# A change to a kernel

A Trainium2 kernel in Tile for eight cores. Each change is traced through the code before it is run; then its result is given, and at the end why.

## The inputs

From the reference program:

~~~python
D_MODEL = 1024
BATCH = 1
SEQ = 1024
DEPTH = 1
CHUNK = 64
Q_BLOCK = 128
EPS = 1e-6
MLSTM_HEADS = 4
MLSTM_HD = D_MODEL // MLSTM_HEADS
MLSTM_W = MLSTM_HEADS * MLSTM_HD
CONV_K = 4
DIFF_HEADS = 8
DIFF_HD = D_MODEL // (2 * DIFF_HEADS)
DIFF_W = DIFF_HEADS * 2 * DIFF_HD
RET_HEADS = 4
RET_HD = D_MODEL // RET_HEADS
RET_W = RET_HEADS * RET_HD
FFN_HIDDEN = -(-8 * D_MODEL // (3 * 256)) * 256
IN_SIZES = (MLSTM_W, MLSTM_W, MLSTM_W, MLSTM_W, MLSTM_HEADS, MLSTM_HEADS,
            DIFF_W, DIFF_W, DIFF_W,
            RET_W, RET_W, RET_W, RET_W,
            3 * D_MODEL)
N_IN = sum(IN_SIZES)
kernel_name = "hybrid_mlstm_diffattn_retention_block"
_drawn_inputs = setup_float32
def setup_float32(seed: int = 0) -> dict:
    key = jax.random.key(0)
    ks = jax.random.split(key, 16)
    f32 = jnp.float32
    def nrm(kk, shape, scale):
        return jax.random.normal(kk, shape, f32) * scale
    x = nrm(ks[0], (BATCH, SEQ, D_MODEL), 1.0)
    norm_gains = 1.0 + nrm(ks[1], (DEPTH, 4, D_MODEL), 0.05)
    w_in = nrm(ks[2], (DEPTH, D_MODEL, N_IN), D_MODEL ** -0.5)
    mlstm_conv = nrm(ks[3], (DEPTH, CONV_K, 2 * MLSTM_W), CONV_K ** -0.5)
    f_bias = jnp.broadcast_to(jnp.linspace(3.0, 6.0, MLSTM_HEADS, dtype=f32), (DEPTH, MLSTM_HEADS))
    i_bias = jnp.zeros((DEPTH, MLSTM_HEADS), f32)
    mlstm_gate_bias = jnp.stack([i_bias, f_bias], axis=1) + nrm(ks[4], (DEPTH, 2, MLSTM_HEADS), 0.1)
    diff_lambda = nrm(ks[5], (DEPTH, 4, DIFF_HD), 0.1)
    diff_subln = 1.0 + nrm(ks[6], (DEPTH, 2 * DIFF_HD), 0.05)
    w_mlstm_out = nrm(ks[7], (DEPTH, MLSTM_W, D_MODEL), MLSTM_W ** -0.5)
    w_diff_out = nrm(ks[8], (DEPTH, DIFF_W, D_MODEL), DIFF_W ** -0.5)
    w_ret_out = nrm(ks[9], (DEPTH, RET_W, D_MODEL), RET_W ** -0.5)
    w_out = nrm(ks[10], (DEPTH, D_MODEL, D_MODEL), D_MODEL ** -0.5)
    w_ffn_in = nrm(ks[11], (DEPTH, D_MODEL, 2 * FFN_HIDDEN), D_MODEL ** -0.5)
    w_ffn_out = nrm(ks[12], (DEPTH, FFN_HIDDEN, D_MODEL), FFN_HIDDEN ** -0.5)
    return {"x": x, "norm_gains": norm_gains, "w_in": w_in, "mlstm_conv": mlstm_conv,
            "mlstm_gate_bias": mlstm_gate_bias, "diff_lambda": diff_lambda,
            "diff_subln": diff_subln, "w_mlstm_out": w_mlstm_out, "w_diff_out": w_diff_out,
            "w_ret_out": w_ret_out, "w_out": w_out, "w_ffn_in": w_ffn_in,
            "w_ffn_out": w_ffn_out}
def setup_float32(seed=0):
    import zlib
    import numpy as np
    out = dict(_drawn_inputs(seed))
    spreads = {}
    factors = {}
    for name, (base, spread) in spreads.items():
        noise = np.random.default_rng([zlib.crc32(name.encode()), seed]).standard_normal(out[name].shape)
        drawn = base * np.exp(spread * noise) if base else spread * noise
        out[name] = __import__('jax').numpy.asarray(drawn.astype(out[name].dtype))
    for name, factor in factors.items():
        out[name] = (out[name] * factor).astype(out[name].dtype)
    return out
def setup_inputs():
    return {k: jnp.asarray(v).astype(jnp.bfloat16) for k, v in setup_float32(0).items()}
~~~

## The kernel

This version passes the check below.

~~~python
from contextlib import ExitStack
import ml_dtypes
import numpy as np
import concourse.bass as bass
from concourse import mybir
from concourse.kernels.custom_comms.mesh import tile_mesh_alltoall_device
from concourse.libnrt import PhysicalAddress
from concourse.replica_groups import get_dma_mask_from_physical, logical_to_physical_core_id
F32 = mybir.dt.float32
BF16 = mybir.dt.bfloat16
ALU = mybir.AluOpType
ACT = mybir.ActivationFunctionType
AX = mybir.AxisListType
D = 1024
S = 1024
P = 128
KB = D // P
NT = S // P
HID = 2816
EPS = 1e-6
GROUPS = [list(range(8))]
LAM_INIT = 0.2
NSC = 16
RT = 2.0 ** -6 / (256.0 * EPS) ** 0.5
def input_shard_spec():
    return {}
def _tables():
    sc = np.zeros((8, P, NSC), np.float32)
    for c in range(8):
        m = c < 4
        sc[c, :, 0] = 1.0 if m else 0.0
        sc[c, :, 1] = 0.0 if m else 1.0
        sc[c, :, 2] = 0.0 if m else 20.0
        sc[c, :, 3] = 0.0 if m else 8.0 * RT
        sc[c, :, 4] = 8.0 * RT if m else 0.0
        gam = 1.0 - 2.0 ** (-5.0 - (c - 4))
        sc[c, :, 5] = 0.0 if m else np.log(gam / (1.0 - gam))
        sc[c, :, 6] = 0.5 if m else 0.0
        sc[c, :, 7] = 0.0 if m else 0.5
        sc[c, :, 8] = -np.log(16.0)
        sc[c, :, 9] = 2.0 ** -6 if m else 0.0
        sc[c, :, 10] = np.log(2.0 ** -12)
    pos = np.arange(S)
    ka = np.zeros((8, 64, S), np.float32)
    qa = np.zeros((8, 64, S), np.float32)
    bd = np.zeros((8, 2, P, P), np.float32)
    q = np.arange(P)[:, None]
    k = np.arange(P)[None, :]
    for c in range(8):
        s = 2.0 ** -(c + 1)
        ka[c, 0] = s * (pos // P) * P
        ka[c, 1] = s * (pos % P)
        ka[c, 2] = 1.0
        ka[c, 3] = 1.0
        ka[c, 32] = 1.0
        qa[c, 0] = 1.0
        qa[c, 1] = 1.0
        qa[c, 2] = -s * (pos // P) * P
        qa[c, 3] = -s * (pos % P)
        cor = np.where(k > q, -2.0 * s * (k - q), 0.0)
        cor = np.where((k // 64) <= (q // 64), cor, -1e30)
        bd[c, 0] = cor
        bd[c, 1] = cor.T
    bf = ml_dtypes.bfloat16
    return sc, ka.astype(bf), qa.astype(bf), bd.astype(bf), np.eye(P).astype(bf)
def kernel(tc, ins, outs):
    nc = tc.nc
    with ExitStack() as es:
        _emit(tc, nc, ins, outs[0], es)
def _emit(tc, nc, ins, out, es):
    sc_np, ka_np, qa_np, bd_np, id_np = _tables()
    sc_d = nc.inline_tensor(sc_np)
    ka_d = nc.inline_tensor(ka_np)
    qa_d = nc.inline_tensor(qa_np)
    bd_d = nc.inline_tensor(bd_np)
    id_d = nc.inline_tensor(id_np)
    x = ins["x"][0]
    gains = ins["norm_gains"][0]
    w_in = ins["w_in"][0]
    conv = ins["mlstm_conv"][0]
    gbias = ins["mlstm_gate_bias"][0]
    dlam = ins["diff_lambda"][0]
    subln = ins["diff_subln"]
    w_outs = [ins["w_mlstm_out"][0], ins["w_diff_out"][0], ins["w_ret_out"][0]]
    w_out = ins["w_out"][0]
    w_f1 = ins["w_ffn_in"][0]
    w_f2 = ins["w_ffn_out"][0]
    pid = nc.partition_id()
    half = pid // 4
    head = pid % 4
    const = es.enter_context(tc.sbuf_pool(name="const", bufs=1))
    mem = es.enter_context(tc.sbuf_pool(name="mem", bufs=1))
    work = es.enter_context(tc.sbuf_pool(name="work", bufs=2))
    psum = es.enter_context(tc.psum_pool(name="psum", bufs=1))
    def at(kb, shape, dt, name):
        return mem.tile(shape, dt, name=name, offset=int(kb * 1024))
    turn = {"a": 0, "b": 0, "c": 0}
    def bank(kind, first, count, banks):
        n = turn[kind]
        turn[kind] += 1
        return psum.tile([P, 512 * banks], F32, name=f"ps{kind}{n}", offset=2048 * (first + n % count * banks))
    def big():
        return bank("a", 0, 2, 2)
    def single():
        return bank("c", 0, 4, 1)
    def small():
        return bank("b", 4, 4, 1)
    eng = mybir.EngineType
    es.enter_context(tc.manual_schedule(engines={eng.PE, eng.SP}))
    xts = []
    for t in range(NT):
        xt = at(131 + 2 * t, [P, D], BF16, f"x{t}")
        nc.sync.dma_start(out=xt[:], in_=x[t * P:(t + 1) * P, :])
        xts.append(xt)
    ident = const.tile([P, P], BF16, name="ident")
    nc.scalar.dma_start(out=ident[:], in_=id_d[:, :])
    gr = const.tile([32, P], BF16, name="gr")
    nc.scalar.dma_start(out=gr[:], in_=gains.rearrange("g (k p) -> (g k) p", p=P))
    def cols(dst, c0, n):
        nc.sync.dma_start(out=dst, in_=w_in[:, bass.ds(c0, n)].rearrange("(k p) n -> p k n", p=P))
    wdk = at(88.75, [P, KB, 2, P], BF16, "wdk")
    cols(wdk[:, :, 1, :], pid * 128 + 5128, 128)
    cols(wdk[:, :, 0, :], pid * 128 + 4104, 128)
    wqk = at(24, [P, KB, 2, 256], BF16, "wqk")
    lbase = pid * 256 + half * 6152
    cols(wqk[:, :, 1, :], lbase + 1024, 256)
    sc = const.tile([P, NSC], F32, name="sc")
    nc.sync.dma_start(out=sc[:], in_=sc_d[bass.ds(pid, 1), :, :].rearrange("o p n -> p (o n)"))
    cvr = const.tile([8, 256], BF16, name="cvr")
    nc.sync.dma_start(out=cvr[0:4, :], in_=conv[:, bass.ds(head * 256, 256)])
    nc.sync.dma_start(out=cvr[4:8, :], in_=conv[:, bass.ds(head * 256 + 1024, 256)])
    kaug = [at(92.75 + 2 * c, [P, S], BF16, f"kaug{c}") for c in range(2)]
    qaug = [at(96.75 + 2 * c, [P, S], BF16, f"qaug{c}") for c in range(2)]
    for c in range(2):
        lo = 64 if c == 0 else 0
        nc.sync.dma_start(out=kaug[c][lo:lo + 64, :], in_=ka_d[bass.ds(pid, 1), :, :].rearrange("o r s -> (o r) s"))
        nc.sync.dma_start(out=qaug[c][lo:lo + 64, :], in_=qa_d[bass.ds(pid, 1), :, :].rearrange("o r s -> (o r) s"))
    bd = const.tile([P, 2, P], BF16, name="bd")
    nc.sync.dma_start(out=bd[:], in_=bd_d[bass.ds(pid, 1), :, :, :].rearrange("o c p n -> p (o c) n"))
    cols(wqk[:, :, 0, :], lbase, 256)
    wvg = at(80.5, [P, KB, 516], BF16, "wvg")
    for i in range(3):
        cols(wvg[:, :, i * P:(i + 1) * P], pid * 128 + 11272 + 1024 * i, 128)
    cols(wvg[:, :, 384:512], pid * 128 + 6152, 128)
    wg = const.tile([P, KB, 8], BF16, name="wg")
    nc.sync.dma_start(out=wg[:], in_=w_in[:, 4096:4104].rearrange("(k p) n -> p k n", p=P))
    gbt = const.tile([P, 8], BF16, name="gbt")
    nc.sync.dma_start(out=gbt[:], in_=gbias.rearrange("a o -> (a o)").partition_broadcast(P))
    wvo = at(32, [P, KB, 2, 256], BF16, "wvo")
    cols(wvo[:, :, 0, :], lbase + 2048, 256)
    cols(wvo[:, :, 1, :], lbase + 3072, 256)
    lamt = const.tile([P, 4, 64], BF16, name="lamt")
    nc.sync.dma_start(out=lamt[:], in_=dlam.rearrange("a b -> (a b)").partition_broadcast(P))
    sub = const.tile([P, 1], BF16, name="sub")
    nc.sync.dma_start(out=sub[:], in_=subln.rearrange("o e -> e o"))
    slots = [0, 8, 16, 163, 24, 56, 64, 80.5, 32, 40, 48, 72, 155, 131, 139, 147]
    ring = []
    for b in (0, 2, 1):
        ring += [(w_outs[b], n * 512, 512) for n in range(2)]
    ring += [(w_out, n * 512, 512) for n in range(2)]
    for c0 in range(0, HID, 512):
        ring += [(w_f1, c0, min(512, HID - c0)), (w_f1, HID + c0, min(512, HID - c0))]
    nk2 = HID // P
    for k0 in range(0, nk2, 4):
        ring.append((None, k0, min(4, nk2 - k0)))
    wr = []
    def issue(upto):
        while len(wr) < min(upto, len(ring)):
            n = len(wr)
            w, c0, wd = ring[n]
            t = at(slots[n % len(slots)], [P, KB * 512], BF16, f"wr{n}")
            if w is None:
                v = t[:].rearrange("p (k n) -> p k n", n=1024)
                nc.sync.dma_start(out=v[:, 0:wd, :], in_=w_f2[c0 * P:(c0 + wd) * P, :].rearrange("(k p) n -> p k n", p=P))
            else:
                v = t[:].rearrange("p (k n) -> p k n", n=512)
                nc.sync.dma_start(out=v[:, :, 0:wd], in_=w[:, c0:c0 + wd].rearrange("(k p) n -> p k n", p=P))
            wr.append(v)
    used = [0]
    def done(n):
        used[0] += n
        if used[0] > 1:
            issue(len(slots) + used[0])
    issue(4)
    g1b = const.tile([P, D], BF16, name="g1b")
    nc.sync.dma_start(out=g1b[:], in_=gains[1, :].partition_broadcast(P))
    g3b = const.tile([P, D], BF16, name="g3b")
    nc.sync.dma_start(out=g3b[:], in_=gains[3, :].partition_broadcast(P))
    xo = const.tile([P, D], BF16, name="xo")
    nc.sync.dma_start(out=xo[:], in_=x[bass.ds(pid * P, P), :])
    mhalf = const.tile([P, 8], F32, name="mhalf")
    ones = const.tile([P, P], F32, name="ones")
    tri = const.tile([P, P], F32, name="tri")
    idf = const.tile([P, P], F32, name="idf")
    vd = at(100.75, [P, NT, 132], BF16, "vd")
    nm = at(102.875, [P, NT, P], BF16, "nm")
    gT = const.tile([P, 32], F32, name="gT")
    hT = at(40, [P, KB, S], BF16, "hT")
    ss = const.tile([P, NT], F32, name="ss")
    def rsqrt(dst, src, scale, eps_):
        n = src.shape[-1]
        nc.vector.tensor_scalar(dst, src, scale, eps_, ALU.mult, ALU.add)
        nc.gpsimd.tensor_tensor(dst, dst, mhalf[:, 0:n], ALU.pow)
    def sq(t, on_act):
        jk = at(56 + 2 * t, [P, D], BF16, f"junk{t}")
        if on_act:
            nc.scalar.activation(jk[:], xts[t][:], ACT.Square, accum_out=ss[:, t:t + 1])
        else:
            nc.vector.tensor_tensor_reduce(
                out=jk[:], in0=xts[t][:], in1=xts[t][:], scale=1.0, scalar=0.0,
                op0=ALU.mult, op1=ALU.add, accum_out=ss[:, t:t + 1])
    def scale_x(t, e):
        e.tensor_scalar(xts[t][:], xts[t][:], ss[:, t:t + 1], None, ALU.mult)
    def tr_x(g):
        for k in range(KB):
            ps = small()
            psb = ps[:].bitcast(BF16)
            for j in range(4):
                nc.tensor.transpose(psb[:, j * P:(j + 1) * P], xts[g * 4 + j][:, k * P:(k + 1) * P], ident[:])
            dst = hT[:, k, g * 512:(g + 1) * 512]
            if k % 2 == 1:
                nc.scalar.mul(dst, psb[:, 0:512], gT[:, k:k + 1])
            else:
                nc.vector.tensor_scalar(dst, psb[:, 0:512], gT[:, k:k + 1], None, ALU.mult)
    def proj_half(ps, w, n):
        for k in range(KB):
            nc.tensor.matmul(ps, w(k), hT[:, k, n * 512:(n + 1) * 512], start=(k == 0), stop=(k == KB - 1))
    def diff_qk(n, which):
        sl_ = slice(n * 512, (n + 1) * 512)
        ps = small()
        proj_half(ps[:], lambda k: wdk[:, k, which, :], n)
        if which == 1:
            nc.scalar.copy(kaug[0][0:64, sl_], ps[0:64, :])
            nc.vector.tensor_copy(kaug[1][64:128, sl_], ps[64:128, :])
        else:
            nc.scalar.mul(qaug[0][0:64, sl_], ps[0:64, :], 0.125)
            nc.vector.tensor_scalar(qaug[1][64:128, sl_], ps[64:128, :], 0.125, None, ALU.mult)
    def warm(n, w, r):
        ps = small()
        for _ in range(n):
            nc.tensor.matmul(ps[:, 0:512], w, r, start=True, stop=True)
    with tc.manual_schedule(engines={eng.Activation, eng.DVE, eng.Pool}):
        nc.gpsimd.memset(mhalf[:], -0.5)
        nc.gpsimd.memset(nm[:], 0.0)
        nc.gpsimd.memset(ones[:], 1.0)
        nc.gpsimd.memset(vd[:, :, 128:132], 1.0)
        nc.gpsimd.affine_select(out=tri[:], in_=ones[:], pattern=[[1, P]], compare_op=ALU.is_ge,
                                fill=0.0, base=0, channel_multiplier=-1)
        nc.gpsimd.tensor_copy(idf[:], ident[:])
        gps = small()
        gpsb = gps[:].bitcast(BF16)
        warm(5, nm[:, 0, :], nm[:, 0:4, :].rearrange("p a b -> p (a b)"))
        nc.tensor.transpose(gpsb[:, 0:32], gr[:], ident[0:32, 0:32])
        warm(14, nm[:, 0, :], nm[:, 0:4, :].rearrange("p a b -> p (a b)"))
        sq(0, True)
        sq(1, False)
        sq(2, True)
        sq(3, False)
        rsqrt(ss[:, 0:4], ss[:, 0:4], 1.0 / D, EPS)
        for t in range(4):
            scale_x(t, nc.vector)
        nc.vector.tensor_copy(gT[:], gpsb[:, 0:32])
        sq(4, True)
        sq(5, False)
        sq(6, True)
        sq(7, True)
        tr_x(0)
        rsqrt(ss[:, 4:8], ss[:, 4:8], 1.0 / D, EPS)
        for t in range(4, 8):
            scale_x(t, nc.vector)
        diff_qk(0, 1)
        diff_qk(0, 0)
        tr_x(1)
    gi = const.tile([P, NT, 2], F32, name="gi")
    bias = const.tile([P, 2], F32, name="bias")
    lf = const.tile([P, NT], F32, name="lf")
    lt = const.tile([P, NT], F32, name="lt")
    pre = const.tile([P, NT + 1], F32, name="pre")
    Fc = const.tile([P, NT], F32, name="Fc")
    uc = const.tile([P, NT], F32, name="uc")
    ub = const.tile([P, NT], F32, name="ub")
    mc = const.tile([P, NT], F32, name="mc")
    enm = const.tile([P, NT], F32, name="enm")
    c8 = const.tile([NT, P], F32, name="c8")
    pm = const.tile([P, NT + 1], F32, name="pm")
    tl = const.tile([P, NT], F32, name="tl")
    Mb = at(121, [P, S], F32, "Mb")
    one = ones[:, 0:1]
    nc.gpsimd.tensor_copy(wvg[:, :, 512:513], wg[:, :, bass.ds(head, 1)])
    nc.gpsimd.tensor_copy(wvg[:, :, 513:514], wg[:, :, bass.ds(head + 4, 1)])
    for i in range(2):
        nc.gpsimd.tensor_copy(bias[:, i:i + 1], gbt[:, bass.ds(head + 4 * i, 1)])
    nc.gpsimd.tensor_scalar(bias[:], bias[:], sc[:, 0:1], None, ALU.mult)
    nc.gpsimd.tensor_add(bias[:, 1:2], bias[:, 1:2], sc[:, 5:6])
    nc.gpsimd.memset(pre[:, 0:1], 0.0)
    nc.gpsimd.memset(pm[:, 0:1], 0.0)
    rows = {}
    def row_a():
        nc.vector.tensor_scalar(lf[:], gi[:, :, 1], sc[:, 0:1], bias[:, 1:2], ALU.mult, ALU.add)
        nc.scalar.activation(lt[:], lf[:], ACT.Abs)
        nc.scalar.activation(lt[:], lt[:], ACT.Exp, scale=-1.0)
        nc.scalar.activation(lt[:], lt[:], ACT.Ln, bias=1.0)
        nc.vector.scalar_tensor_tensor(out=lf[:], in0=lf[:], scalar=0.0, in1=lt[:], op0=ALU.min, op1=ALU.subtract)
        nc.vector.tensor_tensor_scan(out=pre[:, 1:NT + 1], data0=one.to_broadcast([P, NT]), data1=lf[:], initial=0.0,
                                     op0=ALU.mult, op1=ALU.add)
        nc.vector.tensor_scalar(uc[:], gi[:, :, 0], sc[:, 0:1], bias[:, 0:1], ALU.mult, ALU.add)
    def row_b():
        ps = small()
        nc.tensor.matmul(ps[:, 0:NT], tri[:], lf[:], start=True, stop=False)
        nc.tensor.matmul(ps[:, 0:NT], ones[:], pre[:, 0:NT], start=False, stop=True)
        nc.vector.tensor_sub(uc[:], uc[:], ps[:, 0:NT])
        nc.vector.tensor_copy(Fc[:], ps[:, 0:NT])
    def row_c():
        ps = small()
        nc.tensor.matmul(ps[0:NT, 0:P], uc[:], idf[:], start=True, stop=True)
        nc.vector.tensor_tensor_scan(out=c8[:], data0=one[0:NT].to_broadcast([NT, P]), data1=ps[0:NT, 0:P], initial=0.0,
                                     op0=ALU.mult, op1=ALU.max)
        nc.vector.tensor_scalar(ub[:], uc[:], -float(np.log(16.0)), None, ALU.add)
    def row_d():
        mb = [small(), small()]
        for j in range(NT):
            nc.tensor.matmul(mb[j // 4][:, j % 4 * P:(j % 4 + 1) * P], idf[0:NT, j:j + 1].to_broadcast([NT, P]), c8[:], start=True, stop=True)
        ps = small()
        nc.tensor.matmul(ps[:, 0:NT], c8[:], idf[0:NT, 0:NT], start=True, stop=True)
        mv = [m[:].rearrange("p (j n) -> p j n", n=P) for m in mb]
        for n in range(2):
            nc.vector.tensor_copy(tl[:, n * 4:n * 4 + 4], mv[n][:, :, P - 1])
        nc.vector.tensor_tensor_scan(out=pm[:, 1:NT + 1], data0=tl[:], data1=tl[:], initial=0.0, op0=ALU.max, op1=ALU.max)
        for n in range(2):
            nc.vector.tensor_tensor(Mb[:, n * 512:(n + 1) * 512].rearrange("p (j n) -> p j n", n=P), mv[n],
                                    pm[:, n * 4:n * 4 + 4].unsqueeze(2).to_broadcast([P, 4, P]), ALU.max)
        nc.vector.tensor_tensor(mc[:], ps[:, 0:NT], pm[:, 0:NT], ALU.max)
        nc.vector.tensor_add(mc[:], mc[:], Fc[:])
        nc.scalar.activation(enm[:], mc[:], ACT.Exp, scale=-2.0, bias=sc[:, 10:11])
    taps = const.tile([P, 2, 2, 4], F32, name="taps")
    cps = small()
    cpsb = cps[:].bitcast(BF16)
    for h in range(2):
        nc.tensor.transpose(cpsb[:, h * 8:(h + 1) * 8], cvr[:, h * P:(h + 1) * P], ident[0:8, 0:8])
    nc.vector.tensor_scalar(taps[:].rearrange("p a b c -> p (a b c)"), cpsb[:, 0:16], sc[:, 6:7], None, ALU.mult)
    nc.vector.tensor_scalar(taps[:, :, :, 3], taps[:, :, :, 3], sc[:, 7:8], None, ALU.add)
    lp = const.tile([P, 2, 64], F32, name="lp")
    nc.gpsimd.tensor_mul(lp[:], lamt[:, 0:4:2, :], lamt[:, 1:4:2, :])
    ls = const.tile([P, 2], F32, name="ls")
    nc.vector.reduce_sum(ls[:], lp[:], AX.X)
    nc.scalar.activation(ls[:], ls[:], ACT.Exp)
    nlam = const.tile([P, 1], F32, name="nlam")
    nc.vector.tensor_scalar(nlam[:], ls[:, 1:2], ls[:, 0:1], -LAM_INIT, ALU.subtract, ALU.add)
    sub8 = const.tile([P, 1], F32, name="sub8")
    nc.vector.tensor_scalar(sub8[:], sub[:], 1.0 - LAM_INIT, None, ALU.mult)
    lin = {}
    def lin_qk(b, h):
        raw = at(72 + 2.25 * h, [P, S + 4], BF16, f"raw{b}{h}")
        nc.gpsimd.memset(raw[:, 0:4], 0.0)
        acc = at(56 + 4 * h, [P, S], F32, f"acc{b}{h}")
        for n in range(2):
            ps = small()
            proj_half(ps[:], lambda k: wqk[:, k, b, h * P:(h + 1) * P], n)
            nc.scalar.copy(raw[:, 4 + n * 512:516 + n * 512], ps[:])
            nc.scalar.mul(acc[:, n * 512:(n + 1) * 512], ps[:], taps[:, h, b, 3:4])
        for j in range(3):
            nc.vector.scalar_tensor_tensor(out=acc[:], in0=raw[:, j + 1:j + 1 + S], scalar=taps[:, h, b, j:j + 1],
                                           in1=acc[:], op0=ALU.mult, op1=ALU.add)
        lin[b, h] = acc
    def lin_act(b, h):
        acc = lin[b, h]
        th = at(64 + 4 * h, [P, S], F32, f"th{b}{h}")
        nc.scalar.activation(th[:], acc[:], ACT.Tanh, scale=sc[:, 0:1], bias=sc[:, 2:3])
        dst = at(104.875 + 4 * b + 2 * h, [P, S], BF16, f"lin{b}{h}")
        nc.vector.scalar_tensor_tensor(out=dst[:], in0=th[:], scalar=1.0, in1=acc[:], op0=ALU.add, op1=ALU.mult)
        lin[b, h] = dst
    tgs = at(156, [P, NT, 384], BF16, "tgs")
    def vd_gates(t):
        pg, pv = small(), small()
        for k in range(KB):
            h = hT[:, k, t * P:(t + 1) * P]
            nc.tensor.matmul(pg[:, 0:384], h, wvg[:, k, 0:384], start=(k == 0), stop=(k == KB - 1))
            nc.tensor.matmul(pv[:, 0:130], h, wvg[:, k, 384:514], start=(k == 0), stop=(k == KB - 1))
        nc.vector.tensor_copy(vd[:, t, 0:P], pv[:, 0:128])
        nc.vector.tensor_copy(gi[:, t, :], pv[:, 128:130])
        nc.scalar.activation(tgs[:, t, :], pg[:, 0:384], ACT.Tanh, scale=0.5)
    vl = at(112.875, [P, NT, 260], BF16, "vl")
    nc.vector.tensor_copy(vl[:, :, 256:257], sc[:, 9:10].to_broadcast([P, NT, 1]))
    og = at(117, [P, NT, 256], BF16, "og")
    vops = {}
    def lin_vo_half(t, g):
        if g == 0:
            vops[t] = small()
        ps = vops[t]
        for k in range(g * 4, g * 4 + 4):
            nc.tensor.matmul(ps[:], hT[:, k, t * P:(t + 1) * P], wvo[:, k, :, :].rearrange("p a b -> p (a b)"),
                             start=(k == 0), stop=(k == KB - 1))
        if g == 0:
            return
        nc.scalar.copy(vl[:, t, 0:256], ps[:, 0:256])
        tz = at(76.5 + t % 2, [P, 256], F32, f"tz{t}")
        nc.scalar.activation(tz[:], ps[:, 256:512], ACT.Tanh, scale=0.5)
        zz = at(78.5 + t % 2, [P, 256], F32, f"zz{t}")
        nc.vector.tensor_scalar(zz[:], ps[:, 256:512], sc[:, 3:4], sc[:, 4:5], ALU.mult, ALU.add)
        nc.vector.scalar_tensor_tensor(out=og[:, t, :], in0=tz[:], scalar=1.0, in1=zz[:], op0=ALU.add, op1=ALU.mult)
    mrow = [96, 32]
    def row_max(i, c):
        ps = big()
        w = (i + 1) * P
        for n in range(0, w, 512):
            e = min(n + 512, w)
            last = e == w
            nc.tensor.matmul(ps[:, n:e], qaug[c][:, i * P:(i + 1) * P], kaug[c][:, n:e], start=True, stop=not last)
            if last:
                nc.tensor.matmul(ps[:, i * P:w], ident[:], bd[:, 0, :], start=False, stop=True)
        nc.vector.tensor_reduce(nm[:, i, mrow[c]:mrow[c] + 1], ps[:, 0:w], AX.X, ALU.max, negate=True)
    def max_rows(g):
        ps = small()
        for j in range(4):
            nc.tensor.matmul(ps[:, j * P:(j + 1) * P], nm[:, g * 4 + j, :], ident[:], start=True, stop=True)
        nc.vector.tensor_copy(qaug[0][96:97, g * 512:(g + 1) * 512], ps[96:97, :])
        nc.scalar.copy(qaug[1][32:33, g * 512:(g + 1) * 512], ps[32:33, :])
    def chunks(j):
        a = j * P
        r = []
        while a < S:
            e = min(S, (a // 512 + 1) * 512)
            r.append((a, e))
            a = e
        return r
    poff = [0.25 * sum(NT - i for i in range(j)) for j in range(NT)]
    pd = [[None] * NT, [None] * NT]
    pl = [None] * NT
    def diff_scores(j, c):
        ps = big()
        for a, e in chunks(j):
            first = a == j * P
            nc.tensor.matmul(ps[:, a:e], kaug[c][:, j * P:(j + 1) * P], qaug[c][:, a:e], start=True, stop=not first)
            if first:
                nc.tensor.matmul(ps[:, a:a + P], ident[:], bd[:, 1, :], start=False, stop=True)
        pd[c][j] = at(131 + 9 * c + poff[j], [P, S - j * P], BF16, f"pd{c}_{j}")
        nc.scalar.activation(pd[c][j][:], ps[:, j * P:S], ACT.Exp)
    def lin_scores(j):
        ps = big()
        for a, e in chunks(j):
            for h in range(2):
                nc.tensor.matmul(ps[:, a:e], lin[1, h][:, j * P:(j + 1) * P], lin[0, h][:, a:e], start=(h == 0), stop=(h == 1))
        wt = at(158 + 2 * (j % 2), [P, S], BF16, f"wt{j}")
        dg = work.tile([P, P], F32, name="dg")
        nc.vector.tensor_scalar(dg[:], Mb[:, j * P:(j + 1) * P], uc[:, j:j + 1], 0.0, ALU.subtract, ALU.max)
        nc.scalar.activation(dg[:], dg[:], ACT.Exp, scale=-1.0, bias=sc[:, 8:9])
        nc.gpsimd.affine_select(out=wt[:, j * P:(j + 1) * P], in_=dg[:], pattern=[[1, P]], compare_op=ALU.is_ge,
                                fill=0.0, base=0, channel_multiplier=-1)
        if j < NT - 1:
            nc.scalar.activation(wt[:, (j + 1) * P:S], Mb[:, (j + 1) * P:S], ACT.Exp, scale=-1.0, bias=ub[:, j:j + 1])
        pl[j] = at(149 + poff[j], [P, S - j * P], BF16, f"pl{j}")
        nc.vector.tensor_mul(pl[j][:], ps[:, j * P:S], wt[:, j * P:S])
    sd = at(125, [P, NT, P], BF16, "sd")
    oa = at(88.75, [P, NT, P], F32, "oa")
    so_d = const.tile([P, NT], F32, name="so_d")
    dparts = {}
    def diff_values(i):
        ps = single()
        for c in range(2):
            for j in range(i + 1):
                nc.tensor.matmul(ps[:, c * 256:c * 256 + 129], pd[c][j][:, (i - j) * P:(i - j + 1) * P], vd[:, j, 0:129],
                                 start=(j == 0), stop=(j == i))
        rr = work.tile([P, 2], F32, name=f"rr{i % 2}")
        nc.vector.reciprocal(rr[:], ps[:, 0:512].rearrange("p (c n) -> p c n", c=2)[:, :, 128])
        o1 = work.tile([P, P], F32, name=f"o1{i % 2}")
        nc.vector.tensor_scalar(rr[:, 1:2], rr[:, 1:2], nlam[:], None, ALU.mult)
        nc.scalar.mul(o1[:], ps[:, 256:384], rr[:, 1:2])
        dparts[i] = (ps, rr, o1)
    def diff_fin(i):
        ps, rr, o1 = dparts[i]
        nc.vector.scalar_tensor_tensor(out=oa[:, i, :], in0=ps[:, 0:128], scalar=rr[:, 0:1], in1=o1[:], op0=ALU.mult, op1=ALU.add)
        jk = work.tile([P, P], BF16, name="jk2")
        nc.scalar.activation(jk[:], oa[:, i, :], ACT.Square, accum_out=so_d[:, i:i + 1])
    hds = [None] * 4
    def diff_norm(g):
        s2 = slice(g * 2, g * 2 + 2)
        rsqrt(so_d[:, s2], so_d[:, s2], 1.0 / P, EPS)
    def diff_scale(g):
        hd = work.tile([P, 2, P], BF16, name=f"hd{g % 2}")
        for d in range(2):
            nc.scalar.mul(hd[:, d, :], oa[:, g * 2 + d, :], so_d[:, g * 2 + d:g * 2 + d + 1])
        hds[g] = hd
    def diff_transpose(g):
        tp = single()
        tpb = tp[:].bitcast(BF16)
        for j in range(2):
            nc.tensor.transpose(tpb[:, j * P:(j + 1) * P], hds[g][:, j, :], ident[:])
        nc.vector.tensor_scalar(sd[:, g * 2:g * 2 + 2, :].rearrange("p a b -> p (a b)"), tpb[:, 0:256], sub8[:], None, ALU.mult)
    sl = at(127, [P, NT, 256], BF16, "sl")
    hms = [None] * NT
    parts = {}
    def lin_values(i):
        ps = small()
        for j in range(i + 1):
            nc.tensor.matmul(ps[:, 0:257], pl[j][:, (i - j) * P:(i - j + 1) * P], vl[:, j, 0:257],
                             start=(j == 0), stop=(j == i))
        dn = work.tile([P, 1], F32, name="dn")
        nc.vector.tensor_scalar(dn[:], ps[:, 256:257], ps[:, 256:257], enm[:, i:i + 1], ALU.mult, ALU.max)
        jk = work.tile([P, 256], BF16, name="jk3")
        so = work.tile([P, 1], F32, name=f"so2{i % 2}")
        nc.scalar.activation(jk[:], ps[:, 0:256], ACT.Square, scale=RT, accum_out=so[:])
        nc.gpsimd.tensor_add(so[:], so[:], dn[:])
        nc.gpsimd.tensor_tensor(so[:], so[:], mhalf[:, 0:1], ALU.pow)
        parts[i] = (ps, so)
    def lin_fin(i):
        ps, so = parts[i]
        hm = const.tile([P, 256], BF16, name=f"hm{i % 4}")
        nc.vector.scalar_tensor_tensor(out=hm[:], in0=ps[:, 0:256], scalar=so[:], in1=og[:, i, :], op0=ALU.mult, op1=ALU.mult)
        hms[i] = hm
    def lin_transpose(i):
        tp = single()
        tpb = tp[:].bitcast(BF16)
        for d in range(2):
            for h in range(2):
                o = (d * 2 + h) * P
                nc.tensor.transpose(tpb[:, o:o + P], hms[i + d][:, h * P:(h + 1) * P], ident[:])
        nc.scalar.copy(sl[:, i:i + 2, :].rearrange("p a b -> p (a b)"), tpb[:, 0:512])
    rd = const.tile([P, 8, P], BF16, name="rd")
    rl = const.tile([P, 8, 256], BF16, name="rl")
    tgr = const.tile([P, 8, 384], BF16, name="tgr")
    gate = const.tile([1, 8], BF16, name="gate")
    if True:
        diff_qk(1, 1)
        diff_qk(1, 0)
        lin_qk(1, 0)
        vd_gates(0)
        lin_act(1, 0)
        row_max(0, 0)
        vd_gates(1)
        row_max(0, 1)
        lin_qk(1, 1)
        row_max(1, 0)
        vd_gates(2)
        lin_act(1, 1)
        row_max(1, 1)
        vd_gates(3)
        row_max(2, 0)
        row_max(2, 1)
        lin_qk(0, 0)
        row_max(3, 0)
        vd_gates(4)
        lin_act(0, 0)
        row_max(3, 1)
        vd_gates(5)
        row_max(4, 0)
        lin_qk(0, 1)
        issue(5)
        max_rows(0)
        row_max(4, 1)
        vd_gates(6)
        lin_act(0, 1)
        row_max(5, 0)
        vd_gates(7)
        row_a()
        tile_mesh_alltoall_device(tc, tgr[:], tgs[:], replica_groups=GROUPS)
        issue(8)
        row_max(5, 1)
        lin_vo_half(0, 0)
        row_max(6, 0)
        lin_vo_half(0, 1)
        row_max(6, 1)
        lin_vo_half(1, 0)
        row_max(7, 0)
        lin_vo_half(1, 1)
        row_max(7, 1)
        row_b()
        lin_vo_half(2, 0)
        max_rows(1)
        lin_vo_half(2, 1)
        row_c()
        lin_vo_half(3, 0)
        diff_scores(0, 0)
        row_d()
        lin_vo_half(3, 1)
        diff_scores(0, 1)
        for t in range(4, 8):
            lin_scores(2 * (t - 4))
            lin_vo_half(t, 0)
            diff_scores(t - 3, 0)
            diff_scores(t - 3, 1)
            lin_vo_half(t, 1)
            lin_scores(2 * (t - 4) + 1)
        issue(12)
        hs = ExitStack()
        heads = hs.enter_context(tc.collective(replica_groups=GROUPS, shared_outs=[rl[:], rd[:]], sems=2))
        A2A = "R P S F -> S P R F"
        hs.enter_context(tc.manual_schedule(engines={eng.Activation, eng.DVE, eng.Pool}))
        lin_values(0)
        diff_scores(5, 0)
        diff_scores(5, 1)
        lin_values(1)
        diff_scores(6, 0)
        diff_scores(6, 1)
        lin_values(2)
        lin_fin(0)
        diff_scores(7, 0)
        diff_scores(7, 1)
        lin_values(3)
        lin_fin(1)
        diff_values(0)
        lin_values(4)
        lin_fin(2)
        lin_transpose(0)
        diff_fin(0)
        lin_values(5)
        lin_fin(3)
        diff_values(1)
        lin_values(6)
        lin_fin(4)
        diff_fin(1)
        lin_transpose(2)
        lin_values(7)
        lin_fin(5)
        diff_values(2)
        lin_transpose(4)
        lin_fin(6)
        diff_fin(2)
        diff_values(3)
        lin_fin(7)
        lin_transpose(6)
        heads.remote_dma_broadcast_einops(rl[:], sl[:], remote_sem=heads.sems[0], rearrange=A2A)
        diff_norm(0)
        diff_values(4)
        diff_fin(3)
        diff_norm(1)
        diff_scale(0)
        diff_fin(4)
        diff_values(5)
        diff_transpose(0)
        diff_scale(1)
        diff_fin(5)
        diff_norm(2)
        diff_values(6)
        diff_transpose(1)
        diff_fin(6)
        diff_values(7)
        diff_scale(2)
        diff_fin(7)
        diff_transpose(2)
        diff_norm(3)
        heads.wait_inc(heads.sems[0], 16, acquire=[rl[:]])
        nc.sync.dma_start(out=gate[:], in_=rl[0:1, 0, 0:8])
        issue(13)
        diff_scale(3)
        yb = at(92.75, [P, 3, D], BF16, "yb")
        yT = at(98.75, [P, KB, P], BF16, "yT")
        def branch(b, lhs, w0, between=None):
            for n in range(2):
                w = wr[w0 + n]
                ps = small()
                for k in range(KB):
                    if between and (n, k) == (1, 3):
                        between()
                    nc.tensor.matmul(ps[:], lhs(k), w[:, k, :], start=(k == 0), stop=(k == KB - 1))
                done(1)
                nc.vector.scalar_tensor_tensor(
                    out=yb[:, b, n * 512:(n + 1) * 512].rearrange("p (c n) -> p c n", n=P),
                    in0=tgr[:, n * 4:n * 4 + 4, b * P:(b + 1) * P], scalar=1.0,
                    in1=ps[:].rearrange("p (c n) -> p c n", n=P), op0=ALU.add, op1=ALU.mult)
        def diff_end():
            diff_transpose(3)
            heads.remote_dma_broadcast_einops(rd[:], sd[:], remote_sem=heads.sems[1], rearrange=A2A)
            heads.wait_inc(heads.sems[1], 16, acquire=[rd[:]])
            nc.sync.dma_start(out=gate[:], in_=rd[0:1, 0, 0:8])
        branch(0, lambda k: rl[:, k // 2, (k % 2) * P:(k % 2 + 1) * P], 0, diff_end)
        hs.close()
        branch(2, lambda k: rl[:, 4 + k // 2, (k % 2) * P:(k % 2 + 1) * P], 2)
        branch(1, lambda k: rd[:, k, :], 4)
        for n in range(2):
            ps = small()
            for kk in range(4):
                k = n * 4 + kk
                for m, b in enumerate((0, 2, 1)):
                    nc.tensor.matmul(ps[:, kk * P:(kk + 1) * P], yb[:, b, k * P:(k + 1) * P], ident[:], start=(m == 0), stop=(m == 2))
            f = nc.scalar.mul if n == 0 else nc.vector.tensor_scalar_mul
            f(yT[:, n * 4:(n + 1) * 4, :].rearrange("p a b -> p (a b)"), ps[:], 0.5)
        njk = [0]
        def sumsq(dst, src, eng):
            njk[0] += 1
            jk = at(100.75 + njk[0] % 4, [P, 512], BF16, f"jks{njk[0]}")[:, 0:src.shape[-1]]
            if eng == 0:
                nc.scalar.activation(jk, src, ACT.Square, accum_out=dst)
            else:
                nc.vector.tensor_tensor_reduce(out=jk, in0=src, in1=src, scale=1.0, scalar=0.0, op0=ALU.mult, op1=ALU.add, accum_out=dst)
        def rstd(parts, name):
            r = work.tile([P, 1], F32, name=name)
            nc.vector.tensor_scalar(r[:], parts[:, 0:1], 1.0 / D, EPS, ALU.mult, ALU.add)
            for i in range(1, parts.shape[-1]):
                nc.vector.tensor_scalar(r[:], parts[:, i:i + 1], 1.0 / D, r[:], ALU.mult, ALU.add)
            nc.gpsimd.tensor_tensor(r[:], r[:], mhalf[:, 0:1], ALU.pow)
            return r
        x1 = at(104.875, [P, D], F32, "x1o")
        h2T = at(110.875, [P, KB, P], BF16, "h2To")
        yg = at(118.5, [P, D], BF16, "ygo")
        dr = at(120.5, [P, P], BF16, "dr")
        s1 = work.tile([P, 2], F32, name="s1")
        s2 = work.tile([P, 2], F32, name="s2")
        yps = []
        for n in range(2):
            w = wr[6 + n]
            ps = small()
            yps.append(ps)
            for k in range(KB):
                nc.tensor.matmul(ps[:], yT[:, k, :], w[:, k, :], start=(k == 0), stop=(k == KB - 1))
            done(1)
            sumsq(s1[:, n:n + 1], ps[:], 0)
            nc.vector.tensor_mul(yg[:, n * 512:(n + 1) * 512], ps[:], g1b[:, n * 512:(n + 1) * 512])
        r1 = rstd(s1, "r1")
        nc.vector.tensor_scalar(dr[:], ident[:], r1[:], None, ALU.mult)
        xps = [small(), small()]
        for k in range(KB):
            nc.tensor.matmul(xps[k // 4][:, k % 4 * P:(k % 4 + 1) * P], xo[:, k * P:(k + 1) * P], ident[:], start=(k % 4 == 0), stop=False,
                             skip_group_check=True)
        warm(5, ident[:], g1b[:, 0:512])
        for n in range(2):
            for kk in range(4):
                k = n * 4 + kk
                nc.tensor.matmul(xps[n][:, kk * P:(kk + 1) * P], yg[:, k * P:(k + 1) * P], dr[:], start=False, stop=(kk == 3),
                                 skip_group_check=True)
            psb = xps[n]
            for kk in range(4):
                k = n * 4 + kk
                if kk % 2 == 0:
                    nc.scalar.mul(h2T[:, k, :], psb[:, kk * P:(kk + 1) * P], gT[:, 16 + k:17 + k])
                else:
                    nc.vector.tensor_scalar(h2T[:, k, :], psb[:, kk * P:(kk + 1) * P], gT[:, 16 + k:17 + k], None, ALU.mult)
        for n in range(2):
            c = slice(n * 512, (n + 1) * 512)
            nc.vector.scalar_tensor_tensor(out=x1[:, c], in0=yg[:, c], scalar=r1[:], in1=xo[:, c], op0=ALU.mult, op1=ALU.add)
            sumsq(s2[:, n:n + 1], x1[:, c], 0)
        r2 = rstd(s2, "r2")
        r2h = work.tile([P, 1], F32, name="r2h")
        nc.vector.tensor_scalar(r2h[:], r2[:], 0.5, None, ALU.mult)
        r2q = work.tile([P, 1], F32, name="r2q")
        nc.vector.tensor_mul(r2q[:], r2h[:], r2[:])
        fT = at(112.875, [P, nk2, P], BF16, "fTo")
        pend = []
        def ffn_transpose():
            f, k0, nb = pend.pop(0)
            tp = small()
            tpb = tp[:].bitcast(BF16)
            for j in range(nb):
                nc.tensor.transpose(tpb[:, j * P:(j + 1) * P], f[:, j * P:(j + 1) * P], ident[:])
            nc.scalar.copy(fT[:, k0:k0 + nb, :].rearrange("p a b -> p (a b)"), tpb[:, 0:nb * P])
        c0 = 0
        while c0 < HID:
            n = min(512, HID - c0)
            ib_ = c0 // 512
            wa, wu = wr[8 + 2 * ib_], wr[9 + 2 * ib_]
            ps = big()
            if c0 == 0:
                warm(3, ident[:], g1b[:, 0:512])
            for k in range(KB):
                nc.tensor.matmul(ps[:, 0:n], h2T[:, k, :], wa[:, k, 0:n], start=(k == 0), stop=(k == KB - 1))
            for k in range(KB):
                if k == 4 and pend:
                    ffn_transpose()
                nc.tensor.matmul(ps[:, 512:512 + n], h2T[:, k, :], wu[:, k, 0:n], start=(k == 0), stop=(k == KB - 1))
            done(2)
            th = at(124.5 + 2 * (ib_ % 2), [P, 512], F32, f"fth{ib_}")
            nc.scalar.activation(th[:, 0:n], ps[:, 0:n], ACT.Tanh, scale=r2h[:])
            nc.vector.scalar_tensor_tensor(out=th[:, 0:n], in0=th[:, 0:n], scalar=1.0, in1=ps[:, 0:n], op0=ALU.add, op1=ALU.mult)
            f = at(128.5 + ib_ % 2, [P, 512], BF16, f"ff{ib_}")
            nc.vector.scalar_tensor_tensor(out=f[:, 0:n], in0=th[:, 0:n], scalar=r2q[:], in1=ps[:, 512:512 + n], op0=ALU.mult, op1=ALU.mult)
            pend.append((f, c0 // P, n // P))
            c0 += n
        w2 = wr[20:26]
        res = at(122.5, [P, D], BF16, "reso")
        s3 = work.tile([P, 3], F32, name="s3")
        fg = at(92.75, [P, D], F32, "fgo")
        cuts = [(0, 512), (512, 768), (768, 1024)]
        ffps = [small() for _ in cuts]
        def f2(n, k0, k1):
            a, e = cuts[n]
            for k in range(k0, k1):
                nc.tensor.matmul(ffps[n][:, 0:e - a], fT[:, k, :], w2[k // 4][:, k % 4, a:e], start=(k == 0), stop=(k == nk2 - 1))
        f2(0, 0, 8)
        if len(pend) > 1:
            ffn_transpose()
        f2(0, 8, 20)
        f2(1, 0, 8)
        ffn_transpose()
        f2(1, 8, 16)
        f2(0, 20, nk2)
        f2(1, 16, nk2)
        f2(2, 0, nk2)
        def scaled(n):
            a, e = cuts[n]
            nc.vector.tensor_mul(fg[:, a:e], ffps[n][:, 0:e - a], g3b[:, a:e])
        for n, (a, e) in enumerate(cuts):
            sumsq(s3[:, n:n + 1], ffps[n][:, 0:e - a], 0)
            if n < 2:
                scaled(n)
        r3 = rstd(s3, "r3")
        scaled(2)
        for n in range(2):
            c = slice(n * 512, (n + 1) * 512)
            nc.vector.scalar_tensor_tensor(out=res[:, c], in0=fg[:, c], scalar=r3[:], in1=x1[:, c], op0=ALU.mult, op1=ALU.add)
    halves = [slice(n * 512, (n + 1) * 512) for n in range(2)]
    every = [[at(2 * r + n, [P, 512], BF16, f"every{r}{n}") for n in range(2)] for r in range(7)]
    order = (1, 2, 4, 5, 6, 3, 7)
    with tc.collective(replica_groups=GROUPS, shared_outs=[e[:] for ee in every for e in ee], sems=14) as cc:
        for arm in tc.SwitchCoreId([eng.Pool]):
            rank = arm.logical % 8
            first = arm.logical - rank
            core = [logical_to_physical_core_id(first + r, arm.node_id_4, trn_type="TRN2") for r in range(8)]
            assert core[rank] == arm.pa.phys, (core, rank, arm.pa.phys)
            mask = [get_dma_mask_from_physical(core[r], core[0]) for r in range(8)]
            if rank == 0:
                cc.wait_entry_barrier(synchronizes=[e[:] for ee in every for e in ee])
                for n in range(2):
                    for r in order:
                        cc.wait_inc(cc.sems[2 * r - 2 + n], mask[r].bit_count(), acquire=[every[r - 1][n][:]])
            else:
                to = PhysicalAddress.from_phys(core[0], node_id=arm.node_id_4)
                for n in range(2):
                    cc.remote_dma(every[rank - 1][n][:], res[:, halves[n]], remote_sem=cc.sems[2 * rank - 2 + n], pid=to.pnc,
                                  routing_id=to.rid, dma_engine_mask=mask[rank])
    with tc.If(pid == 0):
        for n in range(2):
            nc.sync.dma_start(out=out[0, 0:P, halves[n]], in_=res[:, halves[n]])
            for i, r in enumerate(order):
                e = nc.scalar if i % 2 == 0 else nc.sync
                e.dma_start(out=out[0, r * P:(r + 1) * P, halves[n]], in_=every[r - 1][n][:])
~~~

## The check

Each version is built for the chip and then run in the instruction-level simulator with its race detector on. The run must end, and the outputs must be finite and agree with the reference within bounds. A version can fail by a data race, a semaphore race, a deadlock, NaN or inf, wrong values, a read of memory that it has not written, or a refusal by the build. The simulator fills memory that was never written with NaN and refuses most reads of bytes that still belong to an earlier tile. Tile gives a tile its slot at its first write; tiles of one tag take their slots in the order in which the code first writes them, while other ready work may be reordered; a deadlock over slots is found when the kernel is built. The race detector takes semaphore waits and drains, with what follows from them, as order. Queue order serves between TensorE's matmuls and transposes, except in the row-tile case below; on another engine it does not order a compute instruction's write after an earlier compute instruction's read, whatever the distance. It also counts as data races, when nothing orders them, two engines on one PSUM bank and 32-partition quadrant, reads included; two matmuls from different row tiles of one tiling mode into one bank and quadrant; and two Pool instructions in which different Q7 cores both read or both write the same 16 partitions, the cores being counted from each operand's start partition. A wait on an engine's compute instruction covers its earlier compute instructions. Most reads of SBUF or PSUM bytes last written under another tensor's name are refused, padding included.

## Change 1, to the kernel above

~~~diff
--- before.py
+++ after.py
@@ -574,14 +574,18 @@
         lin_vo_half(3, 1)
         diff_scores(0, 1)
         for t in range(4, 8):
-            lin_scores(2 * (t - 4))
             lin_vo_half(t, 0)
             diff_scores(t - 3, 0)
             diff_scores(t - 3, 1)
+            if t > 4:
+                lin_scores(2 * (t - 5))
             lin_vo_half(t, 1)
-            lin_scores(2 * (t - 4) + 1)
+            if t > 4:
+                lin_scores(2 * (t - 5) + 1)
         issue(12)
         hs = ExitStack()
+        lin_scores(6)
+        lin_scores(7)
         heads = hs.enter_context(tc.collective(replica_groups=GROUPS, shared_outs=[rl[:], rd[:]], sems=2))
         A2A = "R P S F -> S P R F"
         hs.enter_context(tc.manual_schedule(engines={eng.Activation, eng.DVE, eng.Pool}))
@@ -617,26 +621,25 @@
         diff_fin(2)
         diff_values(3)
         lin_fin(7)
+        diff_values(4)
         lin_transpose(6)
         heads.remote_dma_broadcast_einops(rl[:], sl[:], remote_sem=heads.sems[0], rearrange=A2A)
         diff_norm(0)
-        diff_values(4)
         diff_fin(3)
         diff_norm(1)
         diff_scale(0)
         diff_fin(4)
         diff_values(5)
-        diff_transpose(0)
         diff_scale(1)
         diff_fin(5)
         diff_norm(2)
         diff_values(6)
-        diff_transpose(1)
+        diff_transpose(0)
         diff_fin(6)
         diff_values(7)
+        diff_transpose(1)
         diff_scale(2)
         diff_fin(7)
-        diff_transpose(2)
         diff_norm(3)
         heads.wait_inc(heads.sems[0], 16, acquire=[rl[:]])
         nc.sync.dma_start(out=gate[:], in_=rl[0:1, 0, 0:8])
@@ -649,16 +652,18 @@
                 w = wr[w0 + n]
                 ps = small()
                 for k in range(KB):
-                    if between and (n, k) == (1, 3):
-                        between()
+                    if between and k == 3:
+                        between(n)
                     nc.tensor.matmul(ps[:], lhs(k), w[:, k, :], start=(k == 0), stop=(k == KB - 1))
                 done(1)
                 nc.vector.scalar_tensor_tensor(
                     out=yb[:, b, n * 512:(n + 1) * 512].rearrange("p (c n) -> p c n", n=P),
                     in0=tgr[:, n * 4:n * 4 + 4, b * P:(b + 1) * P], scalar=1.0,
                     in1=ps[:].rearrange("p (c n) -> p c n", n=P), op0=ALU.add, op1=ALU.mult)
-        def diff_end():
-            diff_transpose(3)
+        def diff_end(n):
+            diff_transpose(2 + n)
+            if n == 0:
+                return
             heads.remote_dma_broadcast_einops(rd[:], sd[:], remote_sem=heads.sems[1], rearrange=A2A)
             heads.wait_inc(heads.sems[1], 16, acquire=[rd[:]])
             nc.sync.dma_start(out=gate[:], in_=rd[0:1, 0, 0:8])
@@ -696,6 +701,8 @@
         s1 = work.tile([P, 2], F32, name="s1")
         s2 = work.tile([P, 2], F32, name="s2")
         yps = []
+        order = es.enter_context(ExitStack())
+        order.enter_context(tc.manual_schedule(engines={eng.Activation, eng.DVE, eng.Pool}))
         for n in range(2):
             w = wr[6 + n]
             ps = small()
@@ -704,26 +711,25 @@
                 nc.tensor.matmul(ps[:], yT[:, k, :], w[:, k, :], start=(k == 0), stop=(k == KB - 1))
             done(1)
             sumsq(s1[:, n:n + 1], ps[:], 0)
-            nc.vector.tensor_mul(yg[:, n * 512:(n + 1) * 512], ps[:], g1b[:, n * 512:(n + 1) * 512])
+            if n == 0:
+                nc.vector.tensor_mul(yg[:, 0:512], ps[:], g1b[:, 0:512])
         r1 = rstd(s1, "r1")
+        nc.vector.tensor_mul(yg[:, 512:1024], yps[1][:], g1b[:, 512:1024])
         nc.vector.tensor_scalar(dr[:], ident[:], r1[:], None, ALU.mult)
         xps = [small(), small()]
         for k in range(KB):
             nc.tensor.matmul(xps[k // 4][:, k % 4 * P:(k % 4 + 1) * P], xo[:, k * P:(k + 1) * P], ident[:], start=(k % 4 == 0), stop=False,
                              skip_group_check=True)
-        warm(5, ident[:], g1b[:, 0:512])
+        warm(3, ident[:], g1b[:, 0:512])
         for n in range(2):
             for kk in range(4):
                 k = n * 4 + kk
                 nc.tensor.matmul(xps[n][:, kk * P:(kk + 1) * P], yg[:, k * P:(k + 1) * P], dr[:], start=False, stop=(kk == 3),
                                  skip_group_check=True)
-            psb = xps[n]
-            for kk in range(4):
-                k = n * 4 + kk
-                if kk % 2 == 0:
-                    nc.scalar.mul(h2T[:, k, :], psb[:, kk * P:(kk + 1) * P], gT[:, 16 + k:17 + k])
-                else:
-                    nc.vector.tensor_scalar(h2T[:, k, :], psb[:, kk * P:(kk + 1) * P], gT[:, 16 + k:17 + k], None, ALU.mult)
+        nc.vector.tensor_mul(h2T[:, 0:4, :], xps[0][:].rearrange("p (k n) -> p k n", n=P),
+                             gT[:, 16:20].unsqueeze(2).to_broadcast([P, 4, P]))
+        for kk in range(4):
+            nc.scalar.mul(h2T[:, 4 + kk, :], xps[1][:, kk * P:(kk + 1) * P], gT[:, 20 + kk:21 + kk])
         for n in range(2):
             c = slice(n * 512, (n + 1) * 512)
             nc.vector.scalar_tensor_tensor(out=x1[:, c], in0=yg[:, c], scalar=r1[:], in1=xo[:, c], op0=ALU.mult, op1=ALU.add)
@@ -733,6 +739,7 @@
         nc.vector.tensor_scalar(r2h[:], r2[:], 0.5, None, ALU.mult)
         r2q = work.tile([P, 1], F32, name="r2q")
         nc.vector.tensor_mul(r2q[:], r2h[:], r2[:])
+        order.close()
         fT = at(112.875, [P, nk2, P], BF16, "fTo")
         pend = []
         def ffn_transpose():
@@ -753,7 +760,7 @@
             for k in range(KB):
                 nc.tensor.matmul(ps[:, 0:n], h2T[:, k, :], wa[:, k, 0:n], start=(k == 0), stop=(k == KB - 1))
             for k in range(KB):
-                if k == 4 and pend:
+                if k == 4 and pend and c0 + 512 < HID:
                     ffn_transpose()
                 nc.tensor.matmul(ps[:, 512:512 + n], h2T[:, k, :], wu[:, k, 0:n], start=(k == 0), stop=(k == KB - 1))
             done(2)
@@ -777,8 +784,9 @@
         f2(0, 0, 8)
         if len(pend) > 1:
             ffn_transpose()
-        f2(0, 8, 20)
+        f2(0, 8, 16)
         f2(1, 0, 8)
+        f2(0, 16, 20)
         ffn_transpose()
         f2(1, 8, 16)
         f2(0, 20, nk2)
~~~

### Trace

1. The diff, hunk by hunk.
 - Score loop: `lin_scores` trails by one trip, and 6 and 7 follow `issue(12)`. Touches `big` banks 0-3, `wt`, `pl`, `dg`.
 - Values: `diff_values(4)` precedes `lin_transpose(6)`; `diff_transpose(0)` and `(1)` move later. Touches `single` banks 0-3, `hd`, `sd`.
 - `branch`/`diff_end`: `between(n)` at k == 3 of both halves; transposes 2 and 3 go there.
 - Output norm: the name `order` holds an ExitStack with Activation, DVE and Pool in manual order. The second half of `yg` is written after `rstd`; `warm` drops from 5 to 3; `h2T` is written by one DVE multiply and four ACT multiplies.
 - FFN loop: no transpose in the last trip (`c0 + 512 < HID`).
 - Tail: `f2(0, 8, 20)` is split around `f2(1, 0, 8)`. Touches `small` banks 4-7, `fT`, `pend`.

2. Score loop. t = 4 gives no `lin_scores`; t = 5 gives 0 and 1; t = 6 gives 2 and 3; t = 7 gives 4 and 5; then 6 and 7. All eight run once. Does `issue(12)` now overwrite something that 6 and 7 read? It loads wr8 to wr11 at 32, 40, 48 and 72 KiB, each 8 KiB. `lin_scores` reads `lin` (104.875 to 112.875) and `Mb` (121 to 125) and writes `wt` (158 to 162) and `pl` (149 to 158). These are disjoint, and `hT` at 40 is last read by `lin_vo_half(7, 1)`, emitted earlier. The `vops[t]` small stays open across these calls, but they take only `big`. Closed.

3. Single banks, number n in bank n % 4, in the new emission order: 0 values(0), 1 lin_transpose(0), 2 values(1), 3 lin_transpose(2), 4 values(2), 5 lin_transpose(4), 6 values(3), 7 values(4), 8 lin_transpose(6), 9 values(5), 10 values(6), 11 diff_transpose(0), 12 values(7), 13 diff_transpose(1), 14 and 15 diff_transpose(2) and (3). PE, ACT, DVE and Pool are all in manual order here, so does any number n open before number n-4 has its last reader emitted?
 - 7 needs 3, copied out inside `lin_transpose(2)`.
 - 8 needs 4: `diff_fin(2)` is earlier.
 - 10 needs 6: `diff_fin(3)` is earlier.
 - 11 needs 7: `diff_fin(4)` is earlier.
 - 13 needs 9: `diff_fin(5)` is earlier.
 - 14 needs 10: `diff_fin(6)` is earlier; 15 needs 11, copied out at once.
 Closed.

4. Data for the moved transposes. `hds[0]` is set by `diff_scale(0)` and `hds[1]` by `diff_scale(1)`, both before their transposes. The `hd{g % 2}` tags have two slots each, enough for g = 0, 2 and g = 1, 3. `diff_scale(2)` and `diff_scale(3)` both precede `branch(0, ...)`.

5. `diff_end(n)`. At n = 0 it transposes 2 and returns; at n = 1 it transposes 3, then broadcasts `sd`. All four pieces of `sd` are written before the broadcast in emission order, and the one `wait_inc` on `sems[1]` remains once. The transposes land in banks 0-3 while the open accumulation group of `branch` sits in banks 4-7. The Trainium skill's PSUM page limits the clearing by a first matmul to its own bank and quadrants, so the open group keeps its bits. Closed.

6. Output norm. `order` is later rebound to the tuple `(1, 2, 4, 5, 6, 3, 7)`, after `order.close()`, so the second use is the tuple. Smalls here, from a base q: `yps` q and q+1, `xps` q+2 and q+3, `warm` q+4 in the bank of `yps[0]`. The readers of `yps[0]` are the ACT square and the DVE multiply in the n == 0 arm, both emitted before. The late read of `yps[1]` is in bank q+1, which nothing before it reopens. Both halves of `yg` are written before the `dr` matmuls. Closed.

7. New operands for `h2T`. `xps[0][:].rearrange("p (k n) -> p k n", n=P)` is [128, 4, 128] in PSUM; `gT[:, 16:20].unsqueeze(2)` broadcasts to the same shape from SBUF; the output is `h2T[:, 0:4, :]`. One tensor input comes from PSUM, the limit that page gives for VectorE. Gain row 2 starts at 2 * 8 = 16, so 16 to 19 serve k = 0 to 3 and `20 + kk` serves 4 to 7. DVE reads the bank of `xps[0]`, ACT that of `xps[1]`: different banks. Legal.

8. FFN loop by hand, HID = 2816, so c0 = 0, 512, 1024, 1536, 2048, 2560.
 - c0 = 0: `pend` is empty; f0 is appended.
 - c0 = 512: f0 is popped, f1 appended.
 - c0 = 1024: 1536 < 2816, f1 is popped, f2 appended.
 - c0 = 2048: 2560 < 2816, f3 is popped, f4 appended.
 - c0 = 2560: 3072 is not below 2816, nothing is popped; f5 is appended with nb = 2.
 After the loop `pend` holds f4 and f5, two entries. Before the change the last trip popped f4 and only f5 was left, so `if len(pend) > 1` was false.

9. Does the tail read `fT` before it is written? f4 gives k = 16 to 19, f5 gives 20 and 21. The first transpose follows `f2(0, 0, 8)`, the second follows `f2(0, 16, 20)`, and k = 20, 21 are read after that. The data order is right.

10. Do the PSUM banks hold with one more small in the tail? `ffps = [small() for _ in cuts]` takes numbers m, m+1, m+2. `small()` places number n at bank `4 + n % 4`. The conditional `ffn_transpose()` (f4) takes m+3, the fourth bank. The unconditional `ffn_transpose()` (f5) takes m+4, and (m+4) % 4 = m % 4: the bank of `ffps[0]`. In the version before, the f5 transpose was number m+3 and was free.

11. Is `ffps[0]` finished by then? Its order on PE, which is scheduled by hand, is `f2(0, 0, 8)`, f4, `f2(0, 8, 16)`, `f2(1, 0, 8)`, `f2(0, 16, 20)`, f5, `f2(1, 8, 16)`, `f2(0, 20, nk2)`. The group of cut 0 stops only at k = 21 in `f2(0, 20, nk2)`, and `sumsq` and `scaled(0)` read it later still. So the tile of the f5 transpose needs its bank at its first write while `ffps[0]` has accesses to come on the same engine.

12. Can the wait be met another way? `ffps[0]` needs `fT[:, 20, :]` and `fT[:, 21, :]`, copied by `nc.scalar.copy(fT[:, k0:k0 + nb, :]...)` out of that very transpose tile. The cycle is: the transpose waits for the release of `ffps[0]`; the release waits for matmuls k = 20 and 21; they wait for the transpose. Even freely ordered PE work could not break it. Fixed offsets leave no other bank.

13. Weighing. Steps 2 to 7 close, the new DVE read of `xps[0]` and the single rotation among them. Step 12 is a slot cycle that holds on every schedule and every core, because the numbers are Python constants. A stale read or a wrong sum in that bank would need the transpose to proceed without the slot, whereas the slot wait comes first. The forecast is a deadlock over the PSUM slot, found while the kernel is built.

Verdict before the run: it deadlocks (chance of passing: 3 in 100).

### Result

The version deadlocked.

~~~text
concourse.bass_interp.DeadlockException: Deadlock detected!
Tile psb93_1923 (needed by I-1924, InstMatmult from kernel.py::750) is waiting for a slot of tag 'offset=10240 bytes=2048 bufs=1 align_bytes=32' of pool 'psum' (bufs=1); all of that tag's slots are held by psb89_1886.
If the tiles on a line above must be live at the same time, raise bufs= for their tag or give some of them another tag.
If tiles on the same bytes must be live at the same time, give one of them other bytes, for example with offset= or a larger ring window.
Core 0, ins I-1925, InstMatmult from kernel.py::750 deadlocked waiting for instruction I-1924, InstMatmult from kernel.py::750 to start in instruction I-1925
Core 0, ins I-1926, InstTensorCopy from kernel.py::751 deadlocked waiting for instruction I-1924, InstMatmult from kernel.py::750 to complete in instruction I-1926
Core 0, ins I-1926, InstTensorCopy from kernel.py::751 deadlocked waiting for instruction I-1925, InstMatmult from kernel.py::750 to complete in instruction I-1926
Core 0, ins I-1927, InstMatmult from kernel.py::783 deadlocked waiting for instruction I-1925, InstMatmult from kernel.py::750 to start in instruction I-1927
Core 0, ins I-1928, InstMatmult from kernel.py::783 deadlocked waiting for instruction I-1927, InstMatmult from kernel.py::783 to start in instruction I-1928
Core 0, ins I-1929, InstMatmult from kernel.py::783 deadlocked waiting for instruction I-1928, InstMatmult from kernel.py::783 to start in instruction I-1929
Core 0, ins I-1933, InstMatmult from kernel.py::783 deadlocked waiting for instruction I-1932, InstMatmult from /opt
~~~

## Trying a fix

Steps 10 to 12 found this cycle: psb93_1923 is the f5 transpose tile, psb89_1886 is `ffps[0]`, and offset 10240 is bank 5, where 89 and 93 both fall. The repair must give the f5 tile a bank outside `small()`; `single()` keeps the new order.

~~~diff
--- before.py
+++ after.py
@@ -743,7 +743,7 @@
         fT = at(112.875, [P, nk2, P], BF16, "fTo")
         pend = []
-        def ffn_transpose():
+        def ffn_transpose(take=small):
             f, k0, nb = pend.pop(0)
-            tp = small()
+            tp = take()
             tpb = tp[:].bitcast(BF16)
             for j in range(nb):
@@ -788,5 +788,5 @@
         f2(1, 0, 8)
         f2(0, 16, 20)
-        ffn_transpose()
+        ffn_transpose(single)
         f2(1, 8, 16)
         f2(0, 20, nk2)
~~~

Sixteen singles precede this one, so it is number 16, in bank 0. The last tile there is big number 44 of 0 to 45, used at c0 = 2048; its readers make f4 and need nothing from the tail. The f4 transpose keeps psb92, whose bank was last used by the f3 transpose. No tile is added in SBUF. The remaining risk is a race or wrong value hidden behind the build failure, and the trace found none. Chance of passing: 90 in 100.

The patched version passed the check.

The run confirms that moving the f5 transpose to `single` number 16 removes the slot cycle; the patched version was not run on a chip. The patch cures the fault and keeps the change. Against "must give the f5 tile a bank outside `small()`": psb92's bank 4 would also serve once its copy into `fT` is done. The f4 transpose needs no mending, because its bank is free.

## Why change 1 failed

The rule that decides the case is that a tile placed by offset waits for the last use of earlier tiles on its bytes. Tile applies it to the fixed offsets in `bank`.

Before the change the last FFN trip popped f4. The tail then drew one transpose tile, on the fourth `small` bank, free of the three `ffps` tiles.

On a chip. The build stops while the instructions are being ordered, so no program exists and nothing reaches a chip.

The trace in hindsight. The forecast was right. Step 10 decided it by counting to m+4, and step 12 closed the cycle through `fT` blocks 20 and 21. Its remark that fixed offsets leave no other bank holds for the numbers that `small()` hands out, not for PSUM as a whole: the patched version uses bank 0. The failure came from the build, before any run, so it did not settle the checks of steps 2 to 7. The patched version keeps those edits and passes the same check, though no run tested each hunk alone.

To carry over. When a change moves one more tile request into a stretch where a rotating set of PSUM banks already holds open accumulators, count the rotation to the new tile. Then check whether the tile holding that bank needs, before its release, data that the new tile must supply, or has an access that stands behind the new tile's first write on an engine ordered by hand. Either one closes the cycle.
